# A change to a kernel

A Trainium2 kernel in Tile. Each change is traced through the code before it is run; then its result is given, and at the end why.

## The inputs

From the reference program:

~~~python
D_MODEL = 2048
BATCH = 1
SEQ = 256
DEPTH = 2
HEAD_DIM = 128
N_HEADS = D_MODEL // HEAD_DIM
BRANCH_WIDTH = N_HEADS * HEAD_DIM
DSWA_PATTERNS = ((128, 1), (512, 4), (2048, 16))
N_GROUPS = 3
DSWA_QBLOCK = 128
MOBA_BLOCK = 256
MOBA_TOPK = 3
MOBA_QCHUNK = 16
N_MIXERS = 2
N_A = (DEPTH + 1) // 2
N_B = DEPTH // 2
A_IN_WIDTH = (3 * N_GROUPS + 1) * BRANCH_WIDTH
B_IN_WIDTH = 4 * BRANCH_WIDTH
EPS = 1e-6
NEG = -1e30
kernel_name = "hybrid_dilated_moba_adaln_trunk"
_drawn_inputs = setup_inputs
def setup_inputs(seed: int = 0) -> dict:
    key = jax.random.key(seed)
    ks = jax.random.split(key, 10)
    f32 = jnp.float32
    x = jax.random.normal(ks[0], (BATCH, SEQ, D_MODEL), f32)
    c = jax.random.normal(ks[1], (BATCH, D_MODEL), f32)
    norm_w = 1.0 + 0.02 * jax.random.normal(ks[2], (DEPTH, D_MODEL), f32)
    mod_w = jax.random.normal(ks[3], (DEPTH, D_MODEL, 3 * D_MODEL), f32) * (0.5 * D_MODEL ** -0.5)
    mod_b = 0.02 * jax.random.normal(ks[4], (DEPTH, 3 * D_MODEL), f32)
    a_w_in = jax.random.normal(ks[5], (N_A, D_MODEL, A_IN_WIDTH), f32) * D_MODEL ** -0.5
    a_w_out = jax.random.normal(ks[6], (N_A, BRANCH_WIDTH, D_MODEL), f32) * BRANCH_WIDTH ** -0.5
    b_w_in = jax.random.normal(ks[7], (N_B, D_MODEL, B_IN_WIDTH), f32) * D_MODEL ** -0.5
    b_w_out = jax.random.normal(ks[8], (N_B, BRANCH_WIDTH, D_MODEL), f32) * BRANCH_WIDTH ** -0.5
    final_norm_w = 1.0 + 0.02 * jax.random.normal(ks[9], (D_MODEL,), f32)
    return {"x": x, "c": c, "norm_w": norm_w, "mod_w": mod_w, "mod_b": mod_b,
            "a_w_in": a_w_in, "a_w_out": a_w_out, "b_w_in": b_w_in, "b_w_out": b_w_out,
            "final_norm_w": final_norm_w}
def setup_inputs(seed=0):
    import zlib
    import numpy as np
    out = dict(_drawn_inputs(seed))
    spreads = {}
    factors = {'norm_w': 8.0, 'mod_b': 4.903, 'final_norm_w': 2.791}
    for name, (base, spread) in spreads.items():
        noise = np.random.default_rng([zlib.crc32(name.encode()), seed]).standard_normal(out[name].shape)
        drawn = base * np.exp(spread * noise) if base else spread * noise
        out[name] = __import__('jax').numpy.asarray(drawn.astype(out[name].dtype))
    for name, factor in factors.items():
        out[name] = (out[name] * factor).astype(out[name].dtype)
    return out
~~~

## The kernel

This version passes the check below.

~~~python
import itertools
import math
from contextlib import ExitStack
import numpy as np
import concourse.bass as bass
import concourse.tile as tile
from concourse import mybir
from concourse.masks import make_identity
from concourse._compat import with_exitstack
F32 = mybir.dt.float32
F32R = mybir.dt.float32r
AF = mybir.ActivationFunctionType
ALU = mybir.AluOpType
AX = mybir.AxisListType
P = 128
S = 256
D = 2048
KC = D // P
H = 16
DH = 128
EPS = 1e-6
SCALE = DH ** -0.5
GC = 512
NB = 4
SLOPES = [2.0 ** (-8.0 * (i + 1) / H) for i in range(H)]
MASKED = -1.0e33
def distance_masks():
    m = np.arange(P)
    def block(tq, tk, rule):
        d = tq[:, None] - tk[None, :]
        return np.where(rule(d), -d.astype(np.float32), np.float32(MASKED)).astype(np.float32)
    near = lambda d: (d >= 0) & (d <= 128)
    every = lambda n: (lambda d: (d >= 0) & (d % n == 0))
    even, odd, low, high = 2 * m, 2 * m + 1, m, m + P
    cols = [block(even, even, near), block(even, odd, near), block(even, even, every(4)), block(even, even, every(16)),
            block(odd, even, near), block(odd, odd, near)]
    cols += [block(q, k, lambda d: d >= 0) for q, k in ((low, low), (high, low), (high, high))]
    return np.ascontiguousarray(np.concatenate(cols, axis=1))
@with_exitstack
def trunk_kernel(ctx: ExitStack, tc: tile.TileContext, x, c, small_w, mod_t, weights, final_norm_w, dmask, out, laid_out):
    nc = tc.nc
    pool = lambda name, bufs, **k: ctx.enter_context(tc.tile_pool(name=name, bufs=bufs, **k))
    const = pool("const", 1)
    hpool = pool("hpool", 1)
    ypool = pool("ypool", 1)
    rawp = pool("rawp", 5)
    wp = pool("wp", NB)
    tp = pool("tp", 3)
    ptp = pool("ptp", 2)
    tmpp = pool("tmpp", 1)
    small = pool("small", 4)
    actp = pool("actp", 1)
    PS = bass.MemoryType.PSUM
    dram = pool("dram", 1, space=bass.MemoryType.DRAM)
    ps_acc = pool("ps_acc", 4, space=PS)
    ps_s = pool("ps_s", 1, space=PS)
    ps_t = pool("ps_t", 1, space=PS)
    ps_o = pool("ps_o", 1, space=PS)
    ps_y = pool("ps_y", 1, space=PS)
    ctx.enter_context(tc.manual_schedule())
    x_v = x[0].rearrange("(m a) d -> m a d", a=2)
    x_h = x[0].rearrange("(a p) d -> p a d", a=2)
    out_h = out[0].rearrange("(a p) d -> p a d", a=2)
    xnT = [ypool.tile([P, 8, S], F32, name=f"xnT{i}", tag=f"y{i}") for i in range(2)]
    xin = [ypool.tile([P, D], F32, name=f"xin{i}", tag=f"y{2 + i}") for i in range(2)]
    c_row = [actp.tile([P, 1024], F32, name=f"c{i}", tag=f"a{8 + i}") for i in range(2)]
    for i in range(2):
        nc.scalar.dma_start(c_row[i][0:1], c[:, i * 1024:(i + 1) * 1024])
    smalls = const.tile([P, 128], F32, name="smalls")
    nc.sync.dma_start(smalls, small_w)
    nwT, mbT = smalls[:, 0:2 * KC], smalls[:, 2 * KC:]
    gate = [const.tile([P, 1024], F32, name=f"gate{i}") for i in range(2)]
    dm = const.tile([P, 9 * P], F32, name="dm")
    ones = const.tile([P, P], F32, name="ones")
    nc.gpsimd.memset(ones, 1.0)
    ident = const.tile([P, P], F32, name="ident")
    make_identity(nc, ident)
    nhalf = const.tile([P, 2], F32, name="nhalf")
    nc.gpsimd.memset(nhalf, -0.5)
    cb = [const.tile([P, 512], F32, name=f"cb{i}") for i in range(4)]
    eps = const.tile([P, 1], F32, name="eps")
    nc.gpsimd.memset(eps, EPS)
    modq = const.tile([P, 96, 4], F32, name="modq")
    modc = const.tile([P, 96], F32, name="modc")
    sc0 = const.tile([P, KC], F32, name="sc0")
    abB = const.tile([P, KC], F32, name="abB")
    ssp = const.tile([P, 8], F32, name="ssp")
    ssb = const.tile([P, 2], F32, name="ssb")
    for i, (p, t) in enumerate(zip((ps_y, ps_t, ps_s, ps_o), "ytso")):
        pcb = p.tile([P, 512], F32, name="pcb", tag=t)
        nc.tensor.matmul(pcb, ones[0:1], c_row[i // 2][0:1, i % 2 * 512:(i % 2 + 1) * 512], start=True, stop=True)
        nc.scalar.activation(cb[i], pcb, AF.Silu)
    warm_ps = ps_acc.tile([P, GC], F32, name="acc", tag="acc")
    def warm(n):
        for _ in range(n):
            nc.tensor.matmul(warm_ps, ones, cb[0], start=True, stop=True, skip_group_check=True)
    slots = {}
    def slot(i, name, dtype=F32):
        if i < 12:
            return actp.tile([P, 1024], dtype, name=name, tag=f"a{i}")
        y = 2 + (i - 12) // 2
        if i % 2 == 0:
            slots[y] = ypool.tile([P, 2048], F32, name=f"ext{y}", tag=f"y{y}")
        return slots[y][:, (i % 2) * 1024:(i % 2 + 1) * 1024]
    early_raw = itertools.cycle((gate[0], gate[1], dm[:, 0:1024]))
    def mod_unit(layer, b, half):
        early = layer == 0 and b < 32 and b % 16 > 0
        raw = next(early_raw) if early else rawp.tile([P, 1024], F32, name="raw", tag="raw")
        nc.sync.dma_start(raw, mod_t[layer, b, half])
        m = 48 * layer + b
        for i in range(2):
            part, q = raw[:, i * 512:(i + 1) * 512], 2 * half + i
            nc.vector.tensor_tensor_reduce(part, part, cb[q], 1.0, 0.0 if q else mbT[:, m:m + 1],
                                           ALU.mult, ALU.add, modq[:, m, q:q + 1])
    def mod_sums(m, n, step=1):
        cols = slice(m, m + (n - 1) * step + 1, step)
        nc.vector.tensor_reduce(modc[:, cols], modq[:, cols], axis=AX.X, op=ALU.add)
    scratch = {}
    def gate_of(n):
        return gate[n // 2][:, n % 2 * 512:(n % 2 + 1) * 512]
    def gate_write(layer):
        scratch[layer] = dram.tile([KC, P], F32, name=f"gate_rows{layer}", tag=f"g{layer}")
        pt = ps_y.tile([P, 512], F32, name="pgt", tag="y")
        nc.tensor.transpose(pt[:KC, :P], modc[:, 48 * layer + 32:48 * layer + 48], ident)
        rows = small.tile([P, P], F32, name="grows", bufs=1)
        nc.scalar.activation(rows[:KC], pt[:KC, :P], AF.Copy)
        nc.gpsimd.dma_start(scratch[layer], rows[:KC])
    def gate_read(layer):
        for i in range(2):
            rows = scratch[layer][8 * i:8 * i + 8].rearrange("(o b) p -> o (b p)", o=1)
            nc.gpsimd.dma_start(gate[i], rows.to_broadcast([P, 1024]))
    def add_pieces(i0, i1, layer, part):
        for n in range(32):
            at(i0 + n * (i1 - i0) // 32, mod_unit, layer, 16 * part + n // 2, n % 2)
        if part == 2:
            at(i1 + 1, mod_sums, 48 * layer + 32, 16)
            at(i1 + 8, gate_write, layer)
            at(i1 + 10, gate_read, layer)
    def scale_b():
        mod_sums(48, 32)
        nc.vector.tensor_tensor(abB, modc[:, 64:80], nwT[:, KC:], op=ALU.mult)
    def rstd_of(ss, n):
        r = small.tile([P, 2], F32, name="rstd")
        nc.vector.tensor_scalar(r[:, :n], ss, 1.0 / D, EPS, op0=ALU.mult, op1=ALU.add)
        nc.gpsimd.tensor_tensor(r[:, :n], r[:, :n], nhalf[:, :n], op=ALU.pow)
        return r
    def split(dst, src):
        hi = dst[:, :, 0]
        nc.scalar.activation(hi, src, AF.Copy)
        nc.vector.tensor_tensor(dst[:, :, 1], src, hi.bitcast(F32), op=ALU.subtract)
    start_r = []
    def start_rstd(tt):
        ss = small.tile([P, 2], F32, name="ss0")
        sq = tmpp.tile([P, 1024], F32, name="sq", tag="tmp")
        st = small.tile([P, 1], F32, name="ss1")
        if tt == 0:
            for i in range(2):
                xi = xin[tt][:, i * 1024:(i + 1) * 1024]
                nc.vector.tensor_tensor_reduce(sq, xi, xi, 1.0, 0.0, ALU.mult, ALU.add, ss[:, i:i + 1])
            nc.vector.tensor_tensor(st, ss[:, 0:1], ss[:, 1:2], op=ALU.add)
            start_r.append(rstd_of(st, 1))
            return
        for i in range(2):
            nc.scalar.activation(sq, xin[tt][:, i * 1024:(i + 1) * 1024], AF.Square, accum_out=ss[:, i:i + 1])
            nc.scalar.activation(st, ss[:, i:i + 1], AF.Identity, scale=1.0 / D, bias=st if i else eps)
        r = small.tile([P, 2], F32, name="rstd")
        nc.gpsimd.tensor_tensor(r[:, 0:1], st, nhalf[:, 0:1], op=ALU.pow)
        start_r.append(r)
    def start_first(tt):
        xc = xin[tt][:, 0:P]
        nc.scalar.activation(xc, xc, AF.Copy, scale=start_r[tt][:, 0:1])
        if tt == 0:
            slots["first"] = ps_s.tile([P, 512], F32, name="pxt", tag="s")
        pt = slots["first"]
        nc.tensor.transpose(pt[:, tt * P:(tt + 1) * P], xc, ident)
        if tt == 1:
            nc.scalar.activation(xnT[0][:, 0], pt[:, 0:S], AF.Copy)
    def start_cols(g):
        return slice(max(4 * g, 1), 4 * g + 4)
    def start_scale(g, tt):
        k = start_cols(g)
        xc = xin[tt][:, k.start * P:k.stop * P]
        nc.gpsimd.tensor_scalar(xc, xc, start_r[tt][:, 0:1], None, op0=ALU.mult)
    def start_transpose(g, tt):
        ks = start_cols(g)
        n = ks.stop - ks.start
        pt = (ps_s, ps_o)[tt].tile([P, 512], F32, name="pxt", tag="so"[tt])
        for b in range(n):
            k = ks.start + b
            nc.tensor.transpose(pt[:, b * P:(b + 1) * P], xin[tt][:, k * P:(k + 1) * P], ident)
        nc.scalar.activation(xnT[g // 2][:, ks.start % 8:ks.start % 8 + n, tt * P:(tt + 1) * P],
                             pt[:, :n * P].rearrange("p (k t) -> p k t", k=n), AF.Copy)
    hA = hpool.tile([P, KC, 2, S], F32R, name="hA", tag="h")
    def rows_ready(k):
        mod_sums(k, 2, 16)
        sc, sh = sc0[:, k:k + 1], modc[:, k:k + 1]
        nc.vector.tensor_tensor(sc, modc[:, 16 + k:17 + k], nwT[:, k:k + 1], op=ALU.mult)
        src = xnT[k // 8][:, k % 8]
        hf = tmpp.tile([P, S], F32, name="hf", tag="tmp")
        if k:
            nc.scalar.activation(hA[:, k, 0], src, AF.Identity, scale=sc, bias=sh)
        else:
            nc.vector.tensor_scalar(hA[:, k, 0], src, sc, sh, op0=ALU.mult, op1=ALU.add)
        nc.scalar.activation(hf, src, AF.Identity, scale=sc, bias=sh)
        if k == 0:
            finish_converts(slice(0, 1))
        nc.vector.tensor_tensor(hA[:, k, 1], hf, hA[:, k, 0].bitcast(F32), op=ALU.subtract)
    def moving(ps, st, kcs, w, tts, first, last, halves=(0, 1)):
        wh, wl = w
        for tt in tts:
            for i, kc in zip(halves, kcs):
                o = ps[tt]
                hi, lo = (st(kc)[:, n, tt * P:(tt + 1) * P] for n in range(2))
                f, l = first and kc == kcs[0], last and kc == kcs[-1]
                nc.tensor.matmul(o, hi, wh[:, i], start=f, stop=False, skip_group_check=True)
                nc.tensor.matmul(o, hi, wl[:, i], start=False, stop=False, skip_group_check=True)
                nc.tensor.matmul(o, lo, wh[:, i], start=False, stop=l, skip_group_check=True)
    def stationary(ps, st, kc, w, i, first, last):
        wh, wl = w
        hi, lo = st(kc)[:, 0, :], st(kc)[:, 1, :]
        for h in range(4):
            o = ps[h // 2][:, h % 2 * S:(h % 2 + 1) * S]
            wc = slice(h * P, (h + 1) * P)
            nc.tensor.matmul(o, wh[:, i, wc], hi, start=first and h % 2 == 0, stop=False, skip_group_check=True)
            nc.tensor.matmul(o, wh[:, i, wc], lo, start=False, stop=False, skip_group_check=True)
            nc.tensor.matmul(o, wl[:, i, wc], hi, start=False, stop=last, skip_group_check=True)
    def stationary_heads(st, us, ws, hs, ps_of, low_first):
        cols = lambda h: slice(h * P, (h + 1) * P)
        parts = [(h, u, i) for h in hs for u in range(len(us)) for i in range(2)]
        def high():
            for h, u, i in parts:
                both = st(2 * us[u] + i).rearrange("p a t -> p (a t)")
                nc.tensor.matmul(ps_of(h), ws[u][0][:, i, cols(h)], both, start=us[u] == 0 and i == 0,
                                 stop=low_first and us[u] == 7 and i == 1, skip_group_check=True)
        def low():
            for h, u, i in parts:
                nc.tensor.matmul(ps_of(h)[:, 0:S], ws[u][1][:, i, cols(h)], st(2 * us[u] + i)[:, 0, :], start=False,
                                 stop=not low_first and us[u] == 7 and i == 1, skip_group_check=True)
        for f in (low, high) if low_first else (high, low):
            f()
    units, steps, tasks, first_tasks, conv = [], [], {}, {}, {}
    def add_unit(w, u, n0, hold=None, after=-1):
        return add_halves([(w, 2 * u, n0), (w, 2 * u + 1, n0)], hold, after)
    def add_halves(halves, hold=None, after=-1):
        laid_out.append(halves)
        units.append({"hold": hold, "after": after, "first": None, "last": None})
        return len(units) - 1
    def add_step(ns, pe):
        i = len(steps)
        steps.append((ns, pe))
        for n in ns if isinstance(ns, tuple) else (ns,):
            if units[n]["first"] is None:
                units[n]["first"] = i
            units[n]["last"] = i
        return i
    def at(i, f, *a):
        tasks.setdefault(i, []).append((f, a))
    def at_once(i, f, *a):
        first_tasks.setdefault(i, []).append((f, a))
    to_finish = []
    def convert(n, halves=False):
        raw = rawp.tile([P, 2, GC], F32, name="raw", tag="raw")
        nc.sync.dma_start(raw, weights[n].rearrange("p (c n) -> p c n", c=2))
        if units[n]["hold"] is None:
            wh = wp.tile([P, 2, GC], F32R, name="wh")
            wl = wp.tile([P, 2, GC], F32R, name="wl")
        else:
            wh, wl = (slot(i, "held", F32R).rearrange("p (c n) -> p c n", c=2) for i in units[n]["hold"])
        for c in [slice(0, 1), slice(1, 2)] if halves else [slice(0, 2)]:
            nc.scalar.activation(wh[:, c], raw[:, c], AF.Copy)
        to_finish.append((raw, wh, wl))
        conv[n] = (wh, wl)
    def finish_converts(c=slice(0, 2)):
        for raw, wh, wl in to_finish:
            nc.vector.tensor_tensor(wl[:, c], raw[:, c], wh[:, c].bitcast(F32), op=ALU.subtract)
        if c.stop == 2:
            to_finish.clear()
    def plan_conversions():
        ring, held, e, plan = [], {}, -1, {}
        for n, u in enumerate(units):
            if u["hold"] is None:
                free = max(u["after"], units[ring[-NB]]["last"] if len(ring) >= NB else -1)
                ring.append(n)
            else:
                free = max(u["after"], held.get(u["hold"][0], -1))
                held[u["hold"][0]] = u["last"]
            e = max(e, free, u["first"] - 8)
            plan.setdefault(e, []).append(n)
        return plan
    groups = {}
    def group_ps(key):
        if key not in groups:
            groups[key] = [ps_acc.tile([P, GC], F32, name="acc", tag="acc") for _ in range(2)]
        return groups[key]
    def head_ps(key, h):
        return groups.setdefault((key, h), None) or groups.update(
            {(key, h): ps_acc.tile([P, GC], F32, name="acc", tag="acc")}) or groups[key, h]
    act = {}
    ys = {}
    def act_of(l, j, p):
        if (l, j, p) not in act:
            act[l, j, p] = slot(slot_of(l, j, p), f"act{l}{j}{p}")
        return act[l, j, p]
    def heads_of(l, j, p):
        return act[l, j, p].rearrange("p (h t) -> p h t", h=4)
    def tokens_of(l, j, p, hh):
        return act[l, j, p].rearrange("p (a n) -> p a n", a=2)[:, :, hh * P:(hh + 1) * P]
    def y_of(l, j):
        if (l, j) not in ys:
            ys[l, j] = ypool.tile([P, 4, 2, S], F32R, name=f"y{l}{j}", tag=f"y{j}")
        return ys[l, j]
    def bias_exp(ps, dmc, slope, parts, t):
        n, w = len(parts), parts[-1].stop
        l, m, nm = (small.tile([P, 2], F32, name=i, bufs=8 if i == "l" else None) for i in ("l", "m", "nm"))
        nc.vector.scalar_tensor_tensor(t[:, :w], dmc, slope / SCALE, ps[:, :w], op0=ALU.mult, op1=ALU.add)
        for i, c in enumerate(parts):
            nc.vector.tensor_reduce(m[:, i:i + 1], t[:, c], axis=AX.X, op=ALU.max)
        nc.vector.tensor_scalar(nm[:, :n], m[:, :n], -SCALE, None, op0=ALU.mult)
        for i, c in enumerate(parts):
            nc.scalar.activation(t[:, c], t[:, c], AF.Exp, bias=nm[:, i:i + 1], scale=SCALE, accum_out=l[:, i:i + 1])
        return l
    def normalize(t, l, parts):
        n = len(parts)
        rl = small.tile([P, 2], F32, name="rl")
        nc.vector.reciprocal(rl[:, :n], l[:, :n])
        for i, c in enumerate(parts):
            nc.vector.tensor_scalar(t[:, c], t[:, c], rl[:, i:i + 1], None, op0=ALU.mult)
    def transpose_p(t, n):
        pt = ps_t.tile([P, 512], F32, name="pst", tag="t")
        for b in range(n):
            nc.tensor.transpose(pt[:, b * P:(b + 1) * P], t[:, b * P:(b + 1) * P], ident)
        pT = ptp.tile([P, 4, P], F32, name="pT")
        nc.scalar.activation(pT[:, :n], pt[:, :n * P].rearrange("p (b q) -> p b q", b=n), AF.Copy)
        return pT
    def item_a(j, hh, tt, base, offsets):
        st = {}
        head = 4 * j + hh
        tok = slice(tt * P, (tt + 1) * P)
        blocks = [(0, slice(0, S)), (1, tok), (2, tok)]
        order = blocks if tt == 0 else blocks[1:] + blocks[:1]
        parts = [slice(0, 512)]
        def s0():
            ps = ps_s.tile([P, 512], F32, name="pss", tag="s")
            n = 0
            for g, ks in order:
                w = ks.stop - ks.start
                nc.tensor.matmul(ps[:, n:n + w], heads_of("A", j, f"q{g}")[:, hh, tok],
                                 heads_of("A", j, f"k{g}")[:, hh, ks], start=True, stop=True)
                n += w
            st["t"] = tp.tile([P, 512], F32, name="t")
            st["l"] = bias_exp(ps, dm[:, 256 * tt:256 * tt + 512], SLOPES[head], parts, st["t"])
        def s1():
            normalize(st["t"], st["l"], parts)
        def s2():
            st["pT"] = transpose_p(st["t"], 4)
        def s3():
            po = ps_o.tile([P, 512], F32, name="po", tag="o")
            vs = []
            for g, ks in order:
                vs += [tokens_of("A", j, f"v{g}", hh)[:, a] for a in ((0, 1) if g == 0 else (tt,))]
            for n, vv in enumerate(vs):
                nc.tensor.matmul(po[:, 0:P], vv, st["pT"][:, n], start=n == 0, stop=n == 3)
            y = small.tile([P, S], F32, name="ysb", bufs=2)
            nc.vector.tensor_tensor(y[:, 0:P], po[:, 0:P], heads_of("A", j, "z")[:, hh, tok], op=ALU.mult)
            split(y_of("A", j)[:, hh:hh + 1, :, tt::2], y[:, None, 0:P])
        for n, f in zip(offsets, (s0, s1, s2, s3)):
            at(base + n, f)
    def item_b(j, hh, base, offsets):
        st = {}
        head = 4 * j + hh
        parts = [slice(0, P), slice(P, 3 * P)]
        def s0():
            ps = ps_s.tile([P, 512], F32, name="pss", tag="s")
            for tt, c in enumerate(parts):
                nc.tensor.matmul(ps[:, c], heads_of("B", j, "q")[:, hh, tt * P:(tt + 1) * P],
                                 heads_of("B", j, "k")[:, hh, :(tt + 1) * P], start=True, stop=True)
            st["t"] = tp.tile([P, 512], F32, name="t")
            st["l"] = bias_exp(ps, dm[:, 768:1152], SLOPES[head], parts, st["t"])
        def s1():
            normalize(st["t"], st["l"], parts)
        def s2():
            st["pT"] = transpose_p(st["t"], 3)
        def s3():
            v = tokens_of("B", j, "v", hh)
            po = ps_o.tile([P, 512], F32, name="po", tag="o")
            for tt in range(2):
                for a in range(tt + 1):
                    nc.tensor.matmul(po[:, tt * P:(tt + 1) * P], v[:, a], st["pT"][:, tt + a],
                                     start=a == 0, stop=a == tt)
            y = small.tile([P, S], F32, name="ysb", bufs=2)
            nc.vector.tensor_tensor(y, po[:, 0:S], heads_of("B", j, "z")[:, hh], op=ALU.mult)
            split(y_of("B", j)[:, hh:hh + 1], y[:, None])
        for n, f in zip(offsets, (s0, s1, s2, s3)):
            at(base + n, f)
    PARTS = ["v0", "v1", "v2", "z", "q0", "k0", "q1", "k1", "q2", "k2"]
    PARTS_B = ["v", "z", "q", "k"]
    COL = {"z": 9}
    for g in range(3):
        COL[f"q{g}"], COL[f"k{g}"], COL[f"v{g}"] = 3 * g, 3 * g + 1, 3 * g + 2
    COL_B = {"q": 0, "k": 1, "v": 2, "z": 3}
    SLOTS_A = [list(range(10)), [10, 11, 12, 13, 14, 15, 0, 1, 2, 3],
               [4, 5, 6, 7, 8, 9, 10, 11, 0, 1], [2, 3, 4, 5, 6, 7, 8, 9, 10, 11]]
    XI = [0, 1, 2, 3]
    HOLD = [(4, 5), (6, 7), (8, 9), (10, 11)]
    EARLY = 6
    def slot_of(l, j, p):
        return SLOTS_A[j][PARTS.index(p)] if l == "A" else 4 + (4 * j + PARTS_B.index(p)) % 8
    wA, wB = "a_w_in", "b_w_in"
    st_a = lambda kc: hA[:, kc]
    def product(p, key, st, n, u, first, last):
        def pe():
            moving(group_ps(key), st, (2 * u, 2 * u + 1), conv[n], (0, 1), first, last)
        return add_step(n, pe)
    def product_half(p, key, n, half, kc, first, last):
        def pe():
            if p[0] != "v":
                stationary(group_ps(key), st_a, kc, conv[n], half, first, last)
            else:
                moving(group_ps(key), st_a, (kc,), conv[n], (0, 1), first, last, (half,))
        return add_step(n, pe)
    def whole_part(l, j, p, st, w, col):
        key = (l, j, p)
        ns = [add_unit(w, u, col) for u in range(8)]
        def pe(us, hs, low_first):
            stationary_heads(st, us, [conv[ns[u]] for u in us], hs, lambda h: head_ps(key, h), low_first)
        def evac_head(h):
            ps = groups[key, h]
            dst = act_of(l, j, p)[:, h * S:(h + 1) * S]
            nc.scalar.activation(dst, ps[:, S:2 * S], AF.Copy)
            nc.vector.tensor_tensor(dst, dst, ps[:, 0:S], op=ALU.add)
            if p[0] == "z" and h == 3:
                nc.scalar.activation(act[l, j, p], act[l, j, p], AF.Silu)
        low_first = False
        for us in ((0, 1), (2,), (3,), (4,), (5,), (6, 7)):
            for hs in [(h,) for h in range(4)] if len(us) == 2 else [range(4)]:
                low_first = us[0] > 0 and not low_first
                i = add_step(tuple(ns[u] for u in us), lambda us=us, hs=hs, low_first=low_first: pe(us, hs, low_first))
                if us[-1] == 7:
                    at_once(i, evac_head, hs[0])
        return i
    def evac_visit(key, j, p, first):
        for n, ps in enumerate(groups[key]):
            dst = act_of("A", j, p)[:, n * GC:(n + 1) * GC]
            if first:
                nc.scalar.activation(dst, ps, AF.Copy)
            else:
                nc.vector.tensor_tensor(dst, dst, ps, op=ALU.add)
    def evac(l, j, p):
        for n, ps in enumerate(groups[l, j, p]):
            dst = act_of(l, j, p)[:, n * GC:(n + 1) * GC]
            nc.scalar.activation(dst, ps, AF.Silu if p[0] == "z" else AF.Copy)
    def silu_in_place(l, j, p):
        nc.scalar.activation(act[l, j, p], act[l, j, p], AF.Silu)
    first_parts = [(0, p) for p in PARTS] + [(1, p) for p in PARTS[:EARLY]]
    READY = [0]
    for n in (9, 9, 10, 11, 11) + (12,) * 10:
        READY.append(READY[-1] + n)
    done = [0] * len(first_parts)
    visits, t = [], 0
    while min(done) < KC:
        n_ready = sum(r <= t for r in READY)
        n = done.index(min(done)) if n_ready < KC else next(i for i, d in enumerate(done) if d < KC)
        k0 = done[n]
        while done[n] < KC and READY[done[n]] <= t:
            done[n] += 1
            t += 1
        visits.append((n, k0, done[n]))
    halves = [(v, n, k) for v, (n, k0, k1) in enumerate(visits) for k in range(k0, k1)]
    columns = lambda n: COL[first_parts[n][1]] * D + first_parts[n][0] * GC
    for i, (v, n, k) in enumerate(halves):
        if i % 2 == 0:
            m = add_halves([(wA, k2, columns(n2)) for _, n2, k2 in halves[i:i + 2]])
        (j, p), (_, k0, k1) = first_parts[n], visits[v]
        product_half(p, ("visit", v), m, i % 2, k, k == k0, k == k1 - 1)
        if k == k1 - 1:
            at_once(i, evac_visit, ("visit", v), j, p, k0 == 0)
            if k == KC - 1 and p == "z":
                at(i + 1, silu_in_place, "A", j, p)
            if (j, p) == (0, PARTS[-1]) and k == KC - 1:
                first_group_end = i
    for k in range(1, KC):
        i0, i1 = READY[k - 1], READY[k]
        for n in range(4):
            at(max(0, i1 - 4 - (3 - n) * (i1 - i0) // 4), mod_unit, 0, (16 if n < 2 else 0) + k, n % 2)
        at(i1 - 3, rows_ready, k)
    for i in range(6):
        at(4 + 3 * (i // 2) + i % 2, start_transpose, 1 + i // 2, i % 2)
    for tt in range(2):
        at(2, start_transpose, 0, tt)
    for j in range(1, 4):
        i0 = len(steps)
        for i in range(8):
            base = first_group_end + 2 + 3 * i if j == 1 else i0 + 1 + 2 * i
            item_a(j - 1, i // 2, i % 2, base, (0, 3, 5, 8) if j == 1 else (0, 1, 3, 5))
        for n, p in enumerate(PARTS[EARLY:] if j == 1 else PARTS):
            if p[0] != "v":
                whole_part("A", j, p, st_a, wA, COL[p] * D + j * GC)
                continue
            for u in range(8):
                m = add_unit(wA, u, COL[p] * D + j * GC)
                i = product(p, ("A", j, p), st_a, m, u, u == 0, u == 7)
            at_once(i, evac, "A", j, p)
    at(READY[-1] + 2, lambda: nc.sync.dma_start(dm, dmask))
    span = (len(halves), len(steps) - 12)
    for n, (layer, part) in enumerate(((0, 2), (1, 0), (1, 1))):
        add_pieces(*(span[0] + (n + k) * (span[1] - span[0]) // 3 for k in range(2)), layer, part)
    at(len(steps) - 8, scale_b)
    def out_steps(l, w, epilogue, hold):
        st = lambda kc: ys[l, kc // 4][:, kc % 4]
        def step(g, u, n=None, tts=(0, 1)):
            n = add_unit(w, u, g * GC) if n is None else n
            def pe():
                moving(group_ps(("o", l, g)), st, (2 * u, 2 * u + 1), conv[n], tts, u == 0, u == 7)
            return add_step(n, pe)
        b0 = len(steps)
        for g in range(2):
            for u in range(6):
                step(g, u)
        for u in (6, 7):
            for g in range(2):
                i = step(g, u)
                if u == 7:
                    at_once(i, epilogue, g, (0, 1))
        for u in range(8):
            i = step(2, u)
        at_once(i, epilogue, 2, (0, 1))
        b1 = len(steps) + 2
        both = 0 if hold else 4
        for u in range(both):
            step(3, u)
        ns = {u: add_unit(w, u, 3 * GC, HOLD[u] if hold and u < 4 else None, b0 + 12 if hold else -1) for u in range(both, 8)}
        for u in range(both, 8):
            mid = step(3, u, ns[u], (0,))
        for tt in range(2):
            at(b1, sums_before, tt)
        at_once(mid, epilogue, 3, (0,))
        for u in range(both, 8):
            i = step(3, u, ns[u], (1,))
        at_once(i, epilogue, 3, (1,))
        return b0, mid, i
    X = {}
    def load_x(g):
        X[g] = slot(XI[g], f"x{g}").rearrange("p (a n) -> p a n", a=2)
        nc.gpsimd.dma_start(X[g], x_h[:, :, g * GC:(g + 1) * GC])
    def epilogue(l):
        def f(g, tts):
            ps = groups["o", l, g]
            tmp = tmpp.tile([P, 2, GC], F32, name="tmp", tag="tmp")
            for tt in tts:
                nc.vector.tensor_tensor(tmp[:, tt], ps[tt], gate_of(g), op=ALU.mult)
            for tt in tts:
                nc.vector.tensor_tensor(X[g][:, tt], X[g][:, tt], tmp[:, tt], op=ALU.add)
                s = ssp[:, tt * 4 + g:tt * 4 + g + 1]
                if g < 3:
                    nc.scalar.activation(tmp[:, tt], X[g][:, tt], AF.Square, accum_out=s)
                else:
                    nc.vector.tensor_tensor_reduce(tmp[:, tt], X[g][:, tt], X[g][:, tt], 1.0 / D, ssb[:, tt:tt + 1],
                                                   ALU.mult, ALU.add, s)
        return f
    def sums_before(tt):
        st = small.tile([P, 1], F32, name="ss1")
        nc.vector.tensor_reduce(st, ssp[:, tt * 4:tt * 4 + 3], axis=AX.X, op=ALU.add)
        nc.vector.tensor_scalar(ssb[:, tt:tt + 1], st, 1.0 / D, EPS, op0=ALU.mult, op1=ALU.add)
    def total_rstd(tt):
        r = small.tile([P, 2], F32, name="rstd")
        nc.gpsimd.tensor_tensor(r[:, 0:1], ssp[:, tt * 4 + 3:tt * 4 + 4], nhalf[:, 0:1], op=ALU.pow)
        return r
    b0, mid, last = out_steps("A", "a_w_out", epilogue("A"), True)
    for i in range(8):
        item_a(3, i // 2, i % 2, b0 + i, (0, 1, 2, 4))
    at(b0 - 10, load_x, 0)
    at(b0 - 10, load_x, 1)
    at(b0 + 12, load_x, 2)
    at(b0 + 12, load_x, 3)
    hB_box = []
    rB, hfB = {}, {}
    def norm_b(tt):
        r = total_rstd(tt)
        rB[tt] = small.tile([P, P], F32, name="diag", bufs=2)
        nc.vector.tensor_scalar(rB[tt], ident, r[:, 0:1], None, op0=ALU.mult)
    def norm_transpose(tt, g):
        if not hB_box:
            hB_box.append(hpool.tile([P, KC, 2, S], F32R, name="hB", tag="h"))
        pt = (ps_s, ps_o, ps_t, ps_y)[g].tile([P, 512], F32, name="pxt", tag="soty"[g])
        for b in range(4):
            nc.tensor.matmul(pt[:, b * P:(b + 1) * P], X[g][:, tt, b * P:(b + 1) * P], rB[tt], start=True, stop=True)
        hf = tp.tile([P, 4, P], F32, name="t")
        n = 4 if tt == 0 and g < 2 else 3 - g % 2
        hs = tmpp.tile([P, 2, P], F32, name="hs", tag="tmp") if n < 4 else hf
        for b in range(4):
            k = 4 * g + b
            src, a, s = pt[:, b * P:(b + 1) * P], abB[:, k:k + 1], modc[:, 48 + k:49 + k]
            if b < n:
                nc.vector.tensor_scalar(hf[:, b], src, a, s, op0=ALU.mult, op1=ALU.add)
            else:
                nc.scalar.activation(hs[:, b - n], src, AF.Identity, scale=a, bias=s)
        hfB[tt, g] = (n, hf[:, :n], hs[:, :4 - n])
    def norm_split(tt, g):
        n, hf, hs = hfB[tt, g]
        split(hB_box[0][:, 4 * g:4 * g + n, :, tt * P:(tt + 1) * P], hf)
        if n < 4:
            split(hB_box[0][:, 4 * g + n:4 * g + 4, :, tt * P:(tt + 1) * P], hs)
    late_low = range(last - 2, last)
    for tt, i in enumerate((mid, last)):
        at_once(i, norm_b, tt)
        for g, n in enumerate((3, 5, 9, 11) if tt == 0 else (4, 5, 6, 8)):
            at_once(i + n, norm_transpose, tt, g)
            at(i + n, norm_split, tt, g)
    st_b = lambda kc: hB_box[0][:, kc]
    for j in range(4):
        i0 = len(steps)
        if j:
            for i in range(4):
                item_b(j - 1, i, i0 + 1 + 4 * i, (0, 1, 3, 5))
        for p in PARTS_B:
            col = COL_B[p] * D + j * GC
            if j == 0 and p == "v":
                ns = [add_unit(wB, u, col, HOLD[u] if u < 4 else None)
                      for u in range(8)]
                for tt in range(2):
                    for u, n in enumerate(ns):
                        def pe(n=n, u=u, tt=tt, key=("B", j, p)):
                            moving(group_ps(key), st_b, (2 * u, 2 * u + 1), conv[n], (tt,), u == 0, u == 7)
                        i = add_step(n, pe)
            elif p != "v":
                i = whole_part("B", j, p, st_b, wB, col)
                continue
            else:
                for u in range(8):
                    i = product(p, ("B", j, p), st_b, add_unit(wB, u, col), u, u == 0, u == 7)
            at_once(i, evac, "B", j, p)
        if j == 1:
            add_pieces(i0, i0 + 64, 1, 2)
    b0, mid, last = out_steps("B", "b_w_out", epilogue("B"), False)
    for i in range(4):
        item_b(3, i, b0 + 2 * i, (0, 1, 2, 4))
    fw = []
    def load_fw():
        for i in range(2):
            fw.append(slot(4 + i, f"fw{i}"))
            nc.gpsimd.dma_start(fw[i], final_norm_w[None, i * 1024:(i + 1) * 1024].to_broadcast([P, 1024]))
    at(b0, load_fw)
    def times_fw(g, tt):
        f = fw[g // 2][:, (g % 2) * GC:(g % 2 + 1) * GC]
        nc.vector.tensor_tensor(X[g][:, tt], X[g][:, tt], f, op=ALU.mult)
    def finish(tt):
        r = total_rstd(tt)
        times_fw(3, tt)
        for g in range(4):
            o = X[g][:, tt]
            if g == 1:
                nc.scalar.activation(o, o, AF.Copy, scale=r[:, 0:1])
            else:
                nc.vector.tensor_scalar(o, o, r[:, 0:1], None, op0=ALU.mult)
            (nc.scalar if g % 2 else nc.sync).dma_start(out_h[:, tt, g * GC:(g + 1) * GC], o)
    for n in range(6):
        at(mid - 5 + n, times_fw, n // 2, n % 2)
    at_once(mid, finish, 0)
    at_once(last, finish, 1)
    plan = plan_conversions()
    for tt in range(2):
        nc.sync.dma_start(xin[tt], x_v[:, tt])
    start_rstd(0)
    start_first(0)
    warm(2)
    for l in range(2):
        m1 = mbT[:, 48 * l + 16:48 * l + 32]
        nc.vector.tensor_scalar(m1, m1, 1.0, None, op0=ALU.add)
    for n in range(4):
        mod_unit(0, 16 if n < 2 else 0, n % 2)
    start_rstd(1)
    start_first(1)
    warm(1)
    for g in range(4):
        for tt in range(2):
            start_scale(g, tt)
    early = plan.pop(-1)
    convert(early[0], True)
    rows_ready(0)
    finish_converts(slice(1, 2))
    for n in early[1:]:
        convert(n)
        finish_converts()
    for i, (n, pe) in enumerate(steps):
        pe()
        for f, a in first_tasks.get(i, []):
            f(*a)
        if i not in late_low:
            finish_converts()
        for m in plan.get(i, []):
            convert(m)
        for f, a in tasks.get(i, []):
            f(*a)
_OUTS = [((1, S, D), "float32")]
def kernel(**inputs):
    import numpy as _np
    import concourse.bacc as _bacc
    import concourse.tile as _tile
    from concourse import mybir as _mybir
    from concourse.bass_utils import run_bass_kernel_spmd as _run
    nc = _bacc.Bacc("TRN2", target_bir_lowering=False, num_devices=1)
    arrays, args, laid_out = {}, [], []
    f32 = lambda a: _np.ascontiguousarray(a, dtype=_np.float32)
    n_units = sum(inputs[n].size for n in ("a_w_in", "a_w_out", "b_w_in", "b_w_out")) // (2 * P * GC)
    by_columns = lambda a: a.reshape(-1, P).T
    given = {
        "x": f32(inputs["x"]), "c": f32(inputs["c"]),
        "small_w": f32(_np.concatenate([by_columns(inputs["norm_w"]), by_columns(inputs["mod_b"])], axis=1)),
        "mod_t": f32(inputs["mod_w"].transpose(0, 2, 1).reshape(2, 48, P, 2, 1024).transpose(0, 1, 3, 2, 4)),
        "weights": _np.empty((n_units, P, 2 * GC), _np.float32),
        "final_norm_w": f32(inputs["final_norm_w"]), "dmask": distance_masks(),
    }
    for name, a in given.items():
        arrays[f"in_{name}_dram"] = a
        args.append(nc.dram_tensor(f"in_{name}_dram", a.shape, _mybir.dt.from_np(a.dtype), kind="ExternalInput").ap())
    for i, (shape, dtype) in enumerate(_OUTS):
        dt = _mybir.dt.from_np(_np.dtype(dtype))
        args.append(nc.dram_tensor(f"out_{i}_dram", shape, dt, kind="ExternalOutput").ap())
    with _tile.TileContext(nc) as tc:
        trunk_kernel(tc, *args, laid_out)
    assert len(laid_out) == n_units
    for n, halves in enumerate(laid_out):
        for i, (w, kc, n0) in enumerate(halves):
            given["weights"][n, :, i * GC:(i + 1) * GC] = inputs[w][0, kc * P:(kc + 1) * P, n0:n0 + GC]
    r = _run(nc, [arrays], core_ids=[0])
    return r.results[0]["out_0_dram"]
~~~

## The check

Each version is built for the chip and then run in the instruction-level simulator with its race detector on. The run must end, and the outputs must be finite and agree with the reference within bounds. A version can fail by a data race, a semaphore race, a deadlock, NaN or inf, wrong values, a read of memory that it has not written, or a refusal by the build. The simulator fills memory that was never written with NaN and refuses most reads of bytes that still belong to an earlier tile. Tile gives a tile its slot at its first write; tiles of one tag take their slots in the order in which the code first writes them, while other ready work may be reordered; a deadlock over slots is found when the kernel is built.

## Change 1, to the kernel above

~~~diff
--- before.py
+++ after.py
@@ -67,7 +67,6 @@
     for i in range(2):
         nc.scalar.dma_start(c_row[i][0:1], c[:, i * 1024:(i + 1) * 1024])
     smalls = const.tile([P, 128], F32, name="smalls")
-    nc.sync.dma_start(smalls, small_w)
     nwT, mbT = smalls[:, 0:2 * KC], smalls[:, 2 * KC:]
     gate = [const.tile([P, 1024], F32, name=f"gate{i}") for i in range(2)]
     dm = const.tile([P, 9 * P], F32, name="dm")
@@ -78,8 +77,6 @@
     nhalf = const.tile([P, 2], F32, name="nhalf")
     nc.gpsimd.memset(nhalf, -0.5)
     cb = [const.tile([P, 512], F32, name=f"cb{i}") for i in range(4)]
-    eps = const.tile([P, 1], F32, name="eps")
-    nc.gpsimd.memset(eps, EPS)
     modq = const.tile([P, 96, 4], F32, name="modq")
     modc = const.tile([P, 96], F32, name="modc")
     sc0 = const.tile([P, KC], F32, name="sc0")
@@ -160,9 +157,11 @@
             nc.vector.tensor_tensor(st, ss[:, 0:1], ss[:, 1:2], op=ALU.add)
             start_r.append(rstd_of(st, 1))
             return
-        for i in range(2):
-            nc.scalar.activation(sq, xin[tt][:, i * 1024:(i + 1) * 1024], AF.Square, accum_out=ss[:, i:i + 1])
-            nc.scalar.activation(st, ss[:, i:i + 1], AF.Identity, scale=1.0 / D, bias=st if i else eps)
+        sq2 = actp.tile([P, 1024], F32, name="sq2", tag="a7")
+        nc.vector.tensor_tensor_reduce(sq, xin[tt][:, 0:1024], xin[tt][:, 0:1024], 1.0 / D, EPS, ALU.mult, ALU.add,
+                                       ss[:, 0:1])
+        nc.scalar.activation(sq2, xin[tt][:, 1024:D], AF.Square, accum_out=ss[:, 1:2])
+        nc.scalar.activation(st, ss[:, 1:2], AF.Identity, scale=1.0 / D, bias=ss[:, 0:1])
         r = small.tile([P, 2], F32, name="rstd")
         nc.gpsimd.tensor_tensor(r[:, 0:1], st, nhalf[:, 0:1], op=ALU.pow)
         start_r.append(r)
@@ -453,7 +452,7 @@
         nc.scalar.activation(act[l, j, p], act[l, j, p], AF.Silu)
     first_parts = [(0, p) for p in PARTS] + [(1, p) for p in PARTS[:EARLY]]
     READY = [0]
-    for n in (9, 9, 10, 11, 11) + (12,) * 10:
+    for n in (10, 10, 11, 11, 11) + (12,) * 6 + (11,) * 4:
         READY.append(READY[-1] + n)
     done = [0] * len(first_parts)
     visits, t = [], 0
@@ -658,17 +657,20 @@
     at_once(mid, finish, 0)
     at_once(last, finish, 1)
     plan = plan_conversions()
-    for tt in range(2):
-        nc.sync.dma_start(xin[tt], x_v[:, tt])
+    nc.sync.dma_start(xin[0], x_v[:, 0])
+    nc.sync.dma_start(smalls, small_w)
     start_rstd(0)
     start_first(0)
     warm(2)
     for l in range(2):
         m1 = mbT[:, 48 * l + 16:48 * l + 32]
         nc.vector.tensor_scalar(m1, m1, 1.0, None, op0=ALU.add)
-    for n in range(4):
-        mod_unit(0, 16 if n < 2 else 0, n % 2)
+    mod_unit(0, 16, 0)
+    mod_unit(0, 0, 0)
+    nc.sync.dma_start(xin[1], x_v[:, 1])
     start_rstd(1)
+    mod_unit(0, 16, 1)
+    mod_unit(0, 0, 1)
     start_first(1)
     warm(1)
     for g in range(4):
~~~

### Trace

1. Hunks in order.
- H1 drops `nc.sync.dma_start(smalls, small_w)` from the setup. It touches `smalls` and its slices `nwT`, `mbT`.
- H2 drops the `eps` tile and its gpsimd memset.
- H3 rewrites `start_rstd(1)`. A new tile `sq2` uses actp tag `a7`; a Vector reduce writes `ss[:, 0:1]`, a Scalar accumulator writes `ss[:, 1:2]`, and one Identity writes `st`.
- H4 changes `READY`, hence `visits`, `halves`, `first_group_end` and every task placed from them.
- H5 reorders the prologue: xin[0], smalls, two `mod_unit`s, xin[1], `start_rstd(1)`, two more `mod_unit`s.

2. H1 and the smalls part of H5: does anything read `smalls` before the new DMA? The slicing `nwT, mbT = ...` issues nothing. The ones/cb loop reads `c_row`. All tasks, `scale_b` and `rows_ready` included, run after the prologue. After the new DMA come `start_rstd(0)` and `start_first(0)`, which read xin, nhalf and ident. The first reader is `nc.vector.tensor_scalar(m1, m1, 1.0, ...)`, traced after the DMA, so Tile orders it. `mod_unit(0, 16, 0)` then reads `mbT[:, 16:17]` with the 1 already added. Closed.

3. H2: is `eps` still named anywhere? Its only use was `bias=st if i else eps`, which H3 removes. `rstd_of` uses the constant `EPS`. Closed.

4. H3 values. The reduce has scale 1/D and start value EPS, so `ss[:,0]` = sum(first half squared)/D + EPS. This is the meaning the epilogue already depends on, where 1/D and `ssb` occupy the same places. Square over 1024:2048 with `accum_out` gives the raw sum in `ss[:,1]`. Identity computes scale*in + bias = sum2/D + sum1/D + EPS. Then pow -0.5 yields the rstd. Before, the first Identity added eps and the second added st: the same quantity. EPS is added once.

5. H3 legality and writers. The Scalar bias is a [P,1] SBUF operand; the Trainium skill's ScalarE page gives out = func(scale*in + bias) with per-partition pointer operands. `ss[:,0:1]` is written by Vector before that read and `ss[:,1:2]` by the Scalar instruction in front; both are dependences of one tile that Tile tracks. In0 and in1 of the reduce are the same AP, so they start in the same quadrant. `sq` is written by Vector and `sq2` by Scalar, so the two streams no longer share a scratch tile. Neither scratch is read.

6. Tag `a7`: who else uses it? The next tile is `actA0k1`: PARTS index 7, slot 7, first written in an `evac_visit` during the steps. `sq2` is first written in the prologue by a Scalar instruction that ends there, so the release comes earlier in program order. `c_row` sits in a8 and a9, not a7. Shape and dtype agree. Tag `tmp` (one slot): sq(0), sq(1), then `hf` in `rows_ready(0)`, each release ahead of the next first write. Closed.

7. H5 queues. Sync order: xin0, smalls, raw, raw, xin1, raw, raw, then the converts. `raw` has 5 slots: four go to the mod units, the fifth to the first convert, and the sixth waits for the reduces of the first mod unit, already traced. Those reduces need cb and smalls, both issued earlier. Vector then waits for xin1, whose DMA waits on nothing. `start_first(1)` still follows `start_rstd(1)`. The four modq columns of m=16 and of m=0 are written before `rows_ready(0)` calls `mod_sums(0, 2, 16)`. No cycle.

8. H4, sums: 10,20,31,42,53, then 65,77,89,101,113,125, then 136,147,158,169. There are 15 increments, so READY has 16 entries. Can a visit be empty and the while loop spin? Before READY[k], t < READY[k] <= 12k < 16k, so some part has done < k and its next row is ready. No empty visit; 256 halves in total, an even count.

9. Are rows ready in time? k=1 (i0=0, i1=10): mod units at steps 0,1,4,6, `rows_ready` at 7, first use at step 10. Its xnT columns come from `start_transpose` group 0 at step 2. k=8: i1=89, `rows_ready` at 86, transposes ended at step 11. k=15 (i0=158, i1=169): mod units at 157,160,163,165, `rows_ready` at 166, use from 169. The `early_raw` cycle ends its use of dm by 165, and dm is loaded at step 171. Closed.

10. Visits by hand, since slot reuse depends on them. Parts 0..8 take one half each (t=9); part 9 takes two (t=11); parts 10,11,12,13 two each (t=19); part 14 three (22); part 15 three (25). Is ext2 (tag y2, shared with xin[0]) written before the last xin reader? Part 12 ends its first visit at step 16 and part 14 (y3) at step 21; the last `start_transpose` is after step 11. Closed.

11. Continuing: part 0 to 3 (27), 1 to 3 (29), 2 to 4 (32), 3,4,5 to 4 (41), 6 to 5 (45), 7 to 5 (49), 8 to 6 (54), 9,10 to 6 (62), 11,12 to 7 (72), 13 to 8 (78), 0,1 to 8 (88), 14,15 to 9 (100), 2,3 to 10 (112), 4 to 11 (119), 5 to 12 (127), 6 to 12 (134), 7 to 13 (142), 8 to 14 (150), 9 to 15 (159), 10 to 15 (168), 11 from 7 to 16 (177). Then all are ready and parts finish in index order. Left in parts 10..15: 1+0+9+8+7+7 = 32, so `first_group_end` = 255-32 = 223.

12. Does group 0's attention end before its slots are rewritten? Its last item has base 223+2+21 = 246 and s3 at 254. Slot 0 (v0) is next written by q1 of group 1: `whole_part` starts at step 256 and its first `evac_head` runs at 264. 254 < 264, so no writer waits on a reader behind it. The first s0 is at 225, after the dm load at 171 and after the k2 evacuation at 223. y0 (shared with xnT[0]) is first written at s3 of the first item, 225+8 = 233, after its last reader `rows_ready(7)` at 74. y1's old reader ends at 166. Closed.

13. Accumulation across the new visits: each visit takes two accumulator tiles out of four, starts with `k == k0`, ends with `k == k1 - 1`, and `evac_visit` copies on k0 == 0 and adds otherwise. Each part's visits cover 0..15 without overlap. `laid_out` records the halves in the new order, so the host packs matching weights. Unit n keeps steps 2n and 2n+1, so the ring of four conversions stays as it was.

14. Weighing: the riskiest new accesses are the bias read of `ss[:, 0:1]`, closed by the traced Vector reduce, and the reuse of group 0's slots, closed by 254 < 264. The moved smalls load precedes every reader. No fault was found; the forecast is that the version passes.

Verdict before the run: it passes the check (chance of passing: 95 in 100).

### Result

The version passed the check. It also gave the right result on a Trainium2 chip.

## Why change 1 passed

A near version deadlocked:

~~~text
DeadlockException: Deadlock detected!
Tile actA1q1_4463 (needed by I-4464, InstActivation from kernel.py::429) is waiting for a slot of tag 'a0' of pool 'actp' (bufs=1); all of that tag's slots are held by actA0v0_247.
Tile raw_4578 (needed by I-4579, InstDMACopy from kernel.py::263) is waiting for a slot of tag 'raw' (without tag= or offset=, a tile's tag is its name) of pool 'rawp' (bufs=5); all of that tag's slots are held by raw_4446, raw_4503, raw_4517, raw_4522, raw_4556.
If the tiles on a line above must be live at the same time, raise bufs= for their tag or give some of them another tag.
  line 719, in kernel: with _tile.TileContext(nc) as tc:
~~~

From that version to this one (the hunks that bear on the fault; 5 others are left out):

~~~diff
--- before.py
+++ after.py
@@ -454,5 +453,5 @@
     first_parts = [(0, p) for p in PARTS] + [(1, p) for p in PARTS[:EARLY]]
     READY = [0]
-    for n in (10, 10, 11) + (12,) * 12:
+    for n in (10, 10, 11, 11, 11) + (12,) * 6 + (11,) * 4:
         READY.append(READY[-1] + n)
     done = [0] * len(first_parts)
~~~

The easiest place to break is the hand-over of slot `a0` from `actA0v0` to `actA1q1`. `for n in (10, 10, 11, 11, 11) + (12,) * 6 + (11,) * 4` fixes the visits, and so `first_group_end`.

Replaying the loop gives 223. The last `item_a` of group 0 has base 223 + 2 + 21 = 246, so its s3, which reads `v0`, runs at 254. `q1` of group 1 starts at step 256 and its first `evac_head` runs at 264. Every reader is therefore traced before the new writer. An `at_once` task runs before the `at` tasks of its step, so with `first_group_end + 31` at most 263 every reader of `v0` is traced before that writer.

The near version had `(10, 10, 11) + (12,) * 12`. The same replay leaves 19 halves in parts 10 to 15, so `first_group_end` is 255 - 19 = 236. The last two items then read `v0` at 264 and 267, behind the writer. The message names this pair: `actA1q1_4463` waits for `a0`, held by `actA0v0_247`. The wait on `raw` is likely downstream.

The rule comes from the message: with `bufs=1`, a new tile waits until the old one is released. The moved `smalls` load still precedes its first reader, the `m1` tensor_scalar.

The trace in hindsight. The forecast was right. Step 12 decided it, with step 11's replay: 223, 254 and 264 all recount. Step 2 is false in "All tasks, `scale_b` and `rows_ready` included, run after the prologue": `rows_ready(0)` is called in the prologue, before the step loop. It still follows the `smalls` load, so the finding stands.

The result settles the slot order and the values of the new rstd. No step rested on left-out lines.

To carry over. When a change retimes a table that places tasks, replay the schedule and compare the last reader of each single-slot tile with the step of the next writer of its tag, including the order of tasks within one step.
